# Accumulation-group start for the paired column blocks of the FFN input GEMM (seven-product Winograd path)

A Trainium2 kernel in Tile, reviewed for correctness before it was run.

## The reference

~~~python
import math
import jax, jax.numpy as jnp
from jax import lax
import numpy as np
D_MODEL = 2048
BATCH = 1
SEQ = 256
DEPTH = 2
HEAD_DIM = 128
N_RET_HEADS = D_MODEL // (2 * HEAD_DIM)
N_NA_HEADS = D_MODEL // (2 * HEAD_DIM)
N_DIFF_HEADS = D_MODEL // (2 * HEAD_DIM)
N_X_HEADS = 4
X_HEAD_DIM = 128
N_MEM = 256
GRID_W = 64
NA_WIN_ROWS = 8
NA_WIN_COLS = 16
RET_CHUNK = 128
ATTN_BLOCK = 128
FFN_HIDDEN = -((-8 * D_MODEL) // (3 * 256)) * 256
RMS_EPS = 1e-6
kernel_name = "hybrid_retention_na_diffattn_encoder"
def rms_norm(x, g):
    xf = x.astype(jnp.float32)
    y = xf * lax.rsqrt(jnp.mean(xf * xf, axis=-1, keepdims=True) + RMS_EPS)
    return (y * g.astype(jnp.float32)).astype(x.dtype)
def alibi_slopes(n):
    return 2.0 ** (-8.0 * jnp.arange(1, n + 1, dtype=jnp.float32) / n)
def chunk_retention(q, k, v, log_gamma, include_diag):
    b, h, s, d = q.shape
    dv = v.shape[-1]
    n = s // RET_CHUNK
    def to_chunks(t):
        return t.reshape(b, h, n, RET_CHUNK, t.shape[-1]).transpose(2, 0, 1, 3, 4)
    idx = jnp.arange(RET_CHUNK, dtype=jnp.float32)
    diff = idx[:, None] - idx[None, :]
    mask = (diff >= 0) if include_diag else (diff > 0)
    d_intra = jnp.where(mask, jnp.exp(log_gamma[:, None, None] * jnp.maximum(diff, 0.0)), 0.0)
    q_decay = jnp.exp(log_gamma[:, None] * (idx + 1.0))[:, :, None]
    k_decay = jnp.exp(log_gamma[:, None] * (RET_CHUNK - 1.0 - idx))[:, :, None]
    c_decay = jnp.exp(log_gamma * RET_CHUNK)[:, None, None]
    def step(state, qkv):
        qc, kc, vc = qkv
        scores = jnp.einsum('bhid,bhjd->bhij', qc, kc) * d_intra
        inner = jnp.einsum('bhij,bhje->bhie', scores, vc)
        cross = jnp.einsum('bhid,bhde->bhie', qc * q_decay, state)
        state = state * c_decay + jnp.einsum('bhjd,bhje->bhde', kc * k_decay, vc)
        return state, inner + cross
    state0 = jnp.zeros((b, h, d, dv), jnp.float32)
    _, out = lax.scan(step, state0, (to_chunks(q), to_chunks(k), to_chunks(v)))
    return out.transpose(1, 2, 0, 3, 4).reshape(b, h, s, dv)
def neighborhood_attention(q, k, v, rpb):
    b, h, s, d = q.shape
    rows = s // GRID_W
    wr = min(NA_WIN_ROWS, rows)
    qg = q.reshape(b, h, rows, GRID_W, d)
    kg = k.reshape(b, h, rows, GRID_W, d)
    vg = v.reshape(b, h, rows, GRID_W, d)
    col = jnp.arange(GRID_W)
    cs = jnp.clip(col - NA_WIN_COLS // 2, 0, GRID_W - NA_WIN_COLS)
    colidx = cs[:, None] + jnp.arange(NA_WIN_COLS)[None, :]
    dc_idx = colidx - col[:, None] + NA_WIN_COLS - 1
    scale = HEAD_DIM ** -0.5
    def row_fn(r):
        rs = jnp.clip(r - wr // 2, 0, rows - wr)
        krow = lax.dynamic_slice_in_dim(kg, rs, wr, axis=2)
        vrow = lax.dynamic_slice_in_dim(vg, rs, wr, axis=2)
        kw = krow[:, :, :, colidx, :]
        vw = vrow[:, :, :, colidx, :]
        qr = lax.dynamic_index_in_dim(qg, r, axis=2, keepdims=False)
        logits = jnp.einsum('bhcd,bhrcjd->bhcrj', qr, kw).astype(jnp.float32) * scale
        dr_idx = rs + jnp.arange(wr) - r + NA_WIN_ROWS - 1
        bias = rpb[:, dr_idx][:, :, dc_idx].astype(jnp.float32)
        logits = logits + bias.transpose(0, 2, 1, 3)[None]
        p = jax.nn.softmax(logits.reshape(b, h, GRID_W, wr * NA_WIN_COLS), axis=-1)
        p = p.reshape(b, h, GRID_W, wr, NA_WIN_COLS)
        return jnp.einsum('bhcrj,bhrcjd->bhcd', p, vw.astype(jnp.float32)).astype(v.dtype)
    out = lax.map(row_fn, jnp.arange(rows))
    return out.transpose(1, 2, 0, 3, 4).reshape(b, h, s, d)
def retention_na_mixer(h, w_in, dec_f, dec_b, ret_g, na_q_g, na_k_g, rpb, w_out):
    b, s, _ = h.shape
    proj = h @ w_in
    rq, rk, rv, rg, nq, nk, nv = jnp.split(proj, 7, axis=-1)
    def heads(t):
        return t.reshape(b, s, -1, HEAD_DIM).transpose(0, 2, 1, 3)
    f32 = jnp.float32
    rq = heads(rq).astype(f32)
    rk = heads(rk).astype(f32) * (HEAD_DIM ** -0.5)
    rv = heads(rv).astype(f32)
    lg_f = jax.nn.log_sigmoid(dec_f.astype(f32))
    lg_b = jax.nn.log_sigmoid(dec_b.astype(f32))
    fwd = chunk_retention(rq, rk, rv, lg_f, True)
    bwd = jnp.flip(chunk_retention(jnp.flip(rq, 2), jnp.flip(rk, 2), jnp.flip(rv, 2), lg_b, False), 2)
    ret = rms_norm(fwd + bwd, ret_g)
    ret = ret.transpose(0, 2, 1, 3).reshape(b, s, -1).astype(h.dtype) * jax.nn.silu(rg)
    na = neighborhood_attention(rms_norm(heads(nq), na_q_g), rms_norm(heads(nk), na_k_g), heads(nv), rpb)
    na = na.transpose(0, 2, 1, 3).reshape(b, s, -1)
    return jnp.concatenate([ret, na], axis=-1) @ w_out
def diff_attention_mixer(h, w_in, q_g, k_g, lq1, lk1, lq2, lk2, out_g, w_out, layer_idx):
    b, s, _ = h.shape
    f32 = jnp.float32
    proj = h @ w_in
    q, k, v = jnp.split(proj, 3, axis=-1)
    q = rms_norm(q.reshape(b, s, N_DIFF_HEADS, 2, HEAD_DIM), q_g).transpose(3, 0, 2, 1, 4)
    k = rms_norm(k.reshape(b, s, N_DIFF_HEADS, 2, HEAD_DIM), k_g).transpose(3, 0, 2, 1, 4)
    vf = v.reshape(b, s, N_DIFF_HEADS, 2 * HEAD_DIM).transpose(0, 2, 1, 3).astype(f32)
    lam_init = 0.8 - 0.6 * math.exp(-0.3 * layer_idx)
    lam = (jnp.exp(jnp.sum(lq1.astype(f32) * lk1.astype(f32)))
           - jnp.exp(jnp.sum(lq2.astype(f32) * lk2.astype(f32))) + lam_init)
    slopes = alibi_slopes(N_DIFF_HEADS)
    scale = HEAD_DIM ** -0.5
    nb = s // ATTN_BLOCK
    qb = q.reshape(2, b, N_DIFF_HEADS, nb, ATTN_BLOCK, HEAD_DIM).transpose(3, 0, 1, 2, 4, 5)
    key_pos = jnp.arange(s, dtype=f32)
    def block_fn(args):
        qblk, bi = args
        qpos = (bi * ATTN_BLOCK + jnp.arange(ATTN_BLOCK)).astype(f32)
        alibi = -slopes[:, None, None] * jnp.abs(qpos[:, None] - key_pos[None, :])
        logits = jnp.einsum('cbhqd,cbhkd->cbhqk', qblk, k).astype(f32) * scale + alibi
        p = jax.nn.softmax(logits, axis=-1)
        a = p[0] - lam * p[1]
        return jnp.einsum('bhqk,bhke->bhqe', a, vf)
    out = lax.map(block_fn, (qb, jnp.arange(nb)))
    out = out.transpose(1, 2, 0, 3, 4).reshape(b, N_DIFF_HEADS, s, 2 * HEAD_DIM)
    out = rms_norm(out, out_g) * (1.0 - lam_init)
    out = out.transpose(0, 2, 1, 3).reshape(b, s, -1).astype(h.dtype)
    return out @ w_out
def memory_cross_attention(h, m, w_q, w_kv, w_o, q_g, k_g):
    b, s, _ = h.shape
    nm = m.shape[1]
    q = rms_norm((h @ w_q).reshape(b, s, N_X_HEADS, X_HEAD_DIM), q_g)
    kv = (m @ w_kv).reshape(b, nm, 2, N_X_HEADS, X_HEAD_DIM)
    k = rms_norm(kv[:, :, 0], k_g)
    v = kv[:, :, 1]
    logits = jnp.einsum('bshd,bmhd->bhsm', q, k).astype(jnp.float32) * (X_HEAD_DIM ** -0.5)
    p = jax.nn.softmax(logits, axis=-1)
    o = jnp.einsum('bhsm,bmhd->bshd', p, v.astype(jnp.float32)).astype(h.dtype)
    return o.reshape(b, s, -1) @ w_o
def swiglu_ffn(h, w_in, w_out):
    g, u = jnp.split(h @ w_in, 2, axis=-1)
    return (jax.nn.silu(g) * u) @ w_out
def setup_inputs(seed: int = 0) -> dict:
    key = jax.random.key(seed)
    ks = list(jax.random.split(key, 32))
    n_even = (DEPTH + 1) // 2
    n_odd = DEPTH // 2
    f32 = jnp.float32
    def w(k, shape, fan_in):
        return jax.random.normal(k, shape, f32) * (fan_in ** -0.5)
    def gain(k, shape):
        return 1.0 + 0.02 * jax.random.normal(k, shape, f32)
    def small(k, shape, sc):
        return sc * jax.random.normal(k, shape, f32)
    ab_width = (N_RET_HEADS + N_NA_HEADS) * HEAD_DIM
    ab_in_cols = 4 * N_RET_HEADS * HEAD_DIM + 3 * N_NA_HEADS * HEAD_DIM
    c_width = N_DIFF_HEADS * 2 * HEAD_DIM
    x_width = N_X_HEADS * X_HEAD_DIM
    base_logit = jnp.asarray(np.log(2.0 ** (5 + np.arange(N_RET_HEADS)) - 1.0), f32)
    return {
        "x": jax.random.normal(ks[0], (BATCH, SEQ, D_MODEL), f32),
        "mem": jax.random.normal(ks[1], (BATCH, N_MEM, D_MODEL), f32),
        "norm_mix_g": gain(ks[2], (DEPTH, D_MODEL)),
        "norm_xattn_g": gain(ks[3], (DEPTH, D_MODEL)),
        "norm_mem_g": gain(ks[4], (DEPTH, D_MODEL)),
        "norm_ffn_g": gain(ks[5], (DEPTH, D_MODEL)),
        "w_in_ab": w(ks[6], (n_even, D_MODEL, ab_in_cols), D_MODEL),
        "ret_decay_fwd": base_logit[None] + small(ks[7], (n_even, N_RET_HEADS), 0.05),
        "ret_decay_bwd": base_logit[None] + small(ks[8], (n_even, N_RET_HEADS), 0.05),
        "ret_out_g": gain(ks[9], (n_even, HEAD_DIM)),
        "na_q_g": gain(ks[10], (n_even, HEAD_DIM)),
        "na_k_g": gain(ks[11], (n_even, HEAD_DIM)),
        "na_rpb": small(ks[12], (n_even, N_NA_HEADS, 2 * NA_WIN_ROWS - 1, 2 * NA_WIN_COLS - 1), 0.1),
        "w_out_ab": w(ks[13], (n_even, ab_width, D_MODEL), ab_width),
        "w_in_c": w(ks[14], (n_odd, D_MODEL, 3 * c_width), D_MODEL),
        "diff_q_g": gain(ks[15], (n_odd, HEAD_DIM)),
        "diff_k_g": gain(ks[16], (n_odd, HEAD_DIM)),
        "lambda_q1": small(ks[17], (n_odd, HEAD_DIM), 0.1),
        "lambda_k1": small(ks[18], (n_odd, HEAD_DIM), 0.1),
        "lambda_q2": small(ks[19], (n_odd, HEAD_DIM), 0.1),
        "lambda_k2": small(ks[20], (n_odd, HEAD_DIM), 0.1),
        "diff_out_g": gain(ks[21], (n_odd, 2 * HEAD_DIM)),
        "w_out_c": w(ks[22], (n_odd, c_width, D_MODEL), c_width),
        "w_xq": w(ks[23], (DEPTH, D_MODEL, x_width), D_MODEL),
        "w_xkv": w(ks[24], (DEPTH, D_MODEL, 2 * x_width), D_MODEL),
        "w_xo": w(ks[25], (DEPTH, x_width, D_MODEL), x_width),
        "xq_g": gain(ks[26], (DEPTH, X_HEAD_DIM)),
        "xk_g": gain(ks[27], (DEPTH, X_HEAD_DIM)),
        "w_ffn_in": w(ks[28], (DEPTH, D_MODEL, 2 * FFN_HIDDEN), D_MODEL),
        "w_ffn_out": w(ks[29], (DEPTH, FFN_HIDDEN, D_MODEL), FFN_HIDDEN),
    }
def reference(x, mem, norm_mix_g, norm_xattn_g, norm_mem_g, norm_ffn_g,
              w_in_ab, ret_decay_fwd, ret_decay_bwd, ret_out_g, na_q_g, na_k_g, na_rpb, w_out_ab,
              w_in_c, diff_q_g, diff_k_g, lambda_q1, lambda_k1, lambda_q2, lambda_k2, diff_out_g, w_out_c,
              w_xq, w_xkv, w_xo, xq_g, xk_g, w_ffn_in, w_ffn_out):
    for i in range(DEPTH):
        j = i // 2
        h = rms_norm(x, norm_mix_g[i])
        if i % 2 == 0:
            x = x + retention_na_mixer(h, w_in_ab[j], ret_decay_fwd[j], ret_decay_bwd[j], ret_out_g[j],
                                       na_q_g[j], na_k_g[j], na_rpb[j], w_out_ab[j])
        else:
            x = x + diff_attention_mixer(h, w_in_c[j], diff_q_g[j], diff_k_g[j], lambda_q1[j], lambda_k1[j],
                                         lambda_q2[j], lambda_k2[j], diff_out_g[j], w_out_c[j], i)
        m = rms_norm(mem, norm_mem_g[i])
        x = x + memory_cross_attention(rms_norm(x, norm_xattn_g[i]), m, w_xq[i], w_xkv[i], w_xo[i], xq_g[i], xk_g[i])
        x = x + swiglu_ffn(rms_norm(x, norm_ffn_g[i]), w_ffn_in[i], w_ffn_out[i])
    return x
_drawn_inputs = setup_inputs
def setup_inputs(seed=0):
    import zlib
    import numpy as np
    out = dict(_drawn_inputs(seed))
    spreads = {}
    factors = {'norm_xattn_g': 8.0,
     'norm_mem_g': 8.0,
     'norm_ffn_g': 2.709,
     'ret_out_g': 4.814,
     'na_q_g': 8.0,
     'na_k_g': 8.0,
     'na_rpb': 3.586,
     'diff_q_g': 6.288,
     'diff_k_g': 6.237,
     'diff_out_g': 5.873,
     'xq_g': 8.0,
     'xk_g': 8.0}
    for name, (base, spread) in spreads.items():
        noise = np.random.default_rng([zlib.crc32(name.encode()), seed]).standard_normal(out[name].shape)
        drawn = base * np.exp(spread * noise) if base else spread * noise
        out[name] = __import__('jax').numpy.asarray(drawn.astype(out[name].dtype))
    for name, factor in factors.items():
        out[name] = (out[name] * factor).astype(out[name].dtype)
    return out
~~~

## The kernel before

This version read memory that it had not written, or went out of bounds:

~~~text
RuntimeError: Attempt to read data for psum tensor acc0_5194 (id: 137) accessed memory that's potentially conflicting with
  - acc0_4570 (line 312, id: 129)
~~~

Parts that the change does not touch are left out, as marked.

~~~python
import math
from collections import deque
from contextlib import ExitStack
import concourse.bass as bass
import concourse.tile as tile
from concourse import mybir
from concourse._compat import with_exitstack
from concourse.masks import make_identity
F32 = mybir.dt.float32
F32R = mybir.dt.float32r
AF = mybir.ActivationFunctionType
ALU = mybir.AluOpType
AX = mybir.AxisListType
P = 128
D = 2048
T = 256
HD = 128
NB = 512
HID = 5632
EPS = 1e-6
SCALE = HD ** -0.5
LAM_INIT = 0.8 - 0.6 * math.exp(-0.3 * 1)
NEG = -1e30
LAND, MOVE = 2, 5
FFN_GROUPS = ((0, 4), (4, 8), (8, 11))
OPENING = {2: (2, 3), 4: (-1,), 6: (4, 5), 8: (-2,), 10: (6, 7), 12: (-3,), 14: (-4,)}
class Side:
    CAP = 5
# ... lines 29 to 36 left out
    def _step(self, task):
        task["on"] = True
        try:
            w = next(task["gen"])
            d, task["cond"] = w if isinstance(w, tuple) else (w, None)
            task["at"] = self.now + d
        except StopIteration:
# ... lines 44 to 72 left out
):
    nc = tc.nc
    def pool(name, bufs, **kw):
        return ctx.enter_context(tc.tile_pool(name=name, bufs=bufs, **kw))
# ... lines 77 to 93 left out
    x_sb = const.tile([P, 2, D], F32, name="x_sb")
# ... lines 95 to 97 left out
    gcol = const.tile([P, P + 11], F32, name="gcol")
    nc.scalar.dma_start(gcol, gains)
    xts = {}
    def load_xt(u):
        xts[u] = att.tile([P, 2, T], F32, tag="att", name="xt")
        nc.sync.dma_start(xts[u], x_t[:, 2 * u:2 * u + 2])
    load_xt(0)
    ident = const.tile([P, P], F32, name="ident")
    make_identity(nc, ident)
    mhalf = const.tile([P, 16], F32, name="mhalf")
    nc.gpsimd.memset(mhalf, -0.5)
    warm = const.tile([P, 1], F32, name="warm")
    nc.scalar.activation(warm, mhalf[:, 0:1], AF.Exp)
    tdiff = const.tile([P, 2, T], F32, name="tdiff")
# ... lines 112 to 114 left out
    wmask = const.tile([P, 64], F32, name="wmask")
# ... lines 116 to 120 left out
        nc.gpsimd.affine_select(hi_v, hi_v, pattern=[[-1, 48]], compare_op=ALU.is_ge,
                                fill=NEG, base=7 - 16, channel_multiplier=1)
    lg = const.tile([P, 16], F32, name="lg")
    nlg = const.tile([P, 16], F32, name="nlg")
    lam = const.tile([P, 1], F32, name="lam")
    c_ret, c_naq, c_nak, c_dq, c_dk, c_do, c_xq, c_xk = 0, 1, 2, 3, 4, 5, 7, 9
    hcol = gcol[:, P:]
    def gain(i, layer, k):
        c = i * 32 + layer * 16 + k
        return gcol[:, c:c + 1]
    def head_gain(c):
        return hcol[:, c:c + 1]
    def params():
        for c, n, f in ((c_naq, 1, SCALE), (c_dq, 1, SCALE), (c_xq, 2, SCALE), (c_do, 2, 1.0 - LAM_INIT)):
            nc.vector.tensor_scalar(hcol[:, c:c + n], hcol[:, c:c + n], f, None, op0=ALU.mult)
        return
        yield
    def decays():
        dec = sm.tile([P, 16], F32, name="dec")
        nc.scalar.dma_start(dec[:, 0:8], dec_f.broadcast_to([P, 8]))
        nc.scalar.dma_start(dec[:, 8:16], dec_b.broadcast_to([P, 8]))
        e_t = sm.tile([P, 16], F32, name="e_t")
        z_t = sm.tile([P, 16], F32, name="z_t")
        z2 = sm.tile([P, 16], F32, name="z2")
        pl = sm.tile([P, 16], F32, name="pl")
        nc.vector.scalar_tensor_tensor(out=e_t, in0=dec, scalar=-1.0, in1=dec, op0=ALU.mult, op1=ALU.min)
        nc.scalar.activation(e_t, e_t, AF.Exp)
        nc.vector.tensor_scalar(z_t, e_t, 2.0, None, op0=ALU.add)
        nc.vector.reciprocal(z_t, z_t)
        nc.vector.tensor_mul(z_t, z_t, e_t)
        nc.vector.tensor_mul(z2, z_t, z_t)
        nc.vector.tensor_scalar(pl, z2, 2.0 / 17.0, 2.0 / 15.0, op0=ALU.mult, op1=ALU.add)
        for n in (13, 11, 9, 7, 5, 3, 1):
            nc.vector.tensor_mul(pl, pl, z2)
            nc.vector.tensor_scalar(pl, pl, 2.0 / n, None, op0=ALU.add)
        nc.vector.tensor_mul(pl, pl, z_t)
        nc.vector.tensor_scalar(nlg, dec, -1.0, 0.0, op0=ALU.mult, op1=ALU.max)
        nc.vector.tensor_add(nlg, nlg, pl)
        nc.vector.tensor_scalar(lg, nlg, -1.0, None, op0=ALU.mult)
        return
        yield
    def lambdas():
        lrow = att.tile([P, 4, HD], F32, tag="att", name="lrow")
        for i, l in enumerate((lq1, lk1, lq2, lk2)):
            nc.scalar.dma_start(lrow[:, i, :], l.broadcast_to([P, HD]))
        lprod = att.tile([P, 2, HD], F32, tag="att", name="lprod")
        lsum = sm.tile([P, 2], F32, name="lsum")
        lr = lrow.rearrange("p (a b) d -> p a b d", b=2)
        nc.vector.tensor_tensor(lprod, lr[:, :, 0, :], lr[:, :, 1, :], op=ALU.mult)
        nc.vector.tensor_reduce(lsum, lprod, axis=AX.X, op=ALU.add)
        nc.scalar.activation(lsum, lsum, AF.Exp)
        nc.vector.scalar_tensor_tensor(out=lam, in0=lsum[:, 1:2], scalar=-1.0, in1=lsum[:, 0:1],
                                       op0=ALU.mult, op1=ALU.add)
        nc.vector.tensor_scalar(lam, lam, LAM_INIT, None, op0=ALU.add)
        return
        yield
    def pair(which, name):
        hi = big.tile([P, 16, T], F32R, tag=f"{which}h", name=f"{name}h")
        lo = big.tile([P, 16, T], F32R, tag=f"{which}l", name=f"{name}l")
        return hi, lo
    side = Side()
    K4 = (0, 512, 1024, 1536)
    KT4 = (0, 4, 8, 12)
    LOOK = 2
    def woven(nblocks, nu, early, lead=2):
        head = [(b, u) for b in range(lead) for u in range(early)]
        head += [(b, u) for b in range(lead) for u in range(early, nu)]
        return head + [(b, u) for b in range(lead, nblocks) for u in range(nu)]
    def by_rows(nblocks, lead):
        head = [(b, 2 * c + u) for c in range(4) for b in range(lead) for u in range(2)]
        return head + [(b, u) for b in range(lead, nblocks) for u in range(8)]
    def by_pairs(nblocks, lead):
        seq = by_rows(lead, lead) if lead else []
        for b in range(lead, nblocks, 2):
            std = [(b + x, 2 * c + h) for c in (1, 2, 3) for x in range(2) for h in range(2)]
            seq += std[:2]
            for p in range(7):
                seq += [(b, ("seven", p)), std[2 + p]]
            seq += std[9:]
        return seq
    plan = []
    def phase(w2, rows, cols, order=None):
        nu = 2 * len(rows)
        plan.append((w2, rows, cols, order or [(b, u) for b in range(len(cols)) for u in range(nu)]))
    four = tuple(b * NB for b in range(4))
    cols_ab = [c + gi * NB for gi in range(2) for c in (4096, 5120, 6144)]
    cols_ab += [c + gi * NB for gi in range(2) for c in (0, 1024, 2048)] + [3072, 3072 + NB]
    cols_c = [c + b * NB for b in range(4) for c in (0, 2048, 4096)]
    start = [(b, 2 * c + u) for c in range(4) for b in range(2) for u in range(2)]
    start += [(b, u) for b in range(2, len(cols_ab)) for u in range(8)]
    for layer in range(2):
        j = layer // 2
        if layer % 2 == 0:
            phase(w_in_ab[j], K4, cols_ab, start)
            phase(w_out_ab[j], (1024, 1536, 0, 512), four, woven(4, 8, 6))
        else:
            phase(w_in_c[j], K4, cols_c, woven(len(cols_c), 8, 6))
            phase(w_out_c[j], K4, four, woven(4, 8, 6))
        phase(w_xkv[layer], K4, (0,))
        phase(w_xq[layer], K4, (0,))
        phase(w_xkv[layer], K4, (NB,))
        phase(w_xo[layer], (0,), four, woven(4, 2, 1))
        for g0, g1 in FFN_GROUPS:
            n = 2 * (g1 - g0)
            cols = [c + b * NB for b in range(g0, g1) for c in (0, HID)]
            phase(w_ffn_in[layer], K4, cols, by_pairs(n, 4 if g0 == 0 else 0))
            phase(w_ffn_out[layer], tuple(b * NB for b in range(g0, g1)), four, woven(4, n, n - 2))
    units = [(i, b, u) for i, ph in enumerate(plan) for b, u in ph[3]]
    sevens = {}
    for n, (i, b, u) in enumerate(units):
        if u == ("seven", 0):
            sevens[n - 6], sevens[n - 4] = (i, b, 0), (i, b, 1)
    ahead = deque()
    raws = {}
    at = {"unit": 0, "phase": 0}
    seven_raw = {}
    def load_seven(i, b, x):
        w2, rows, cols, _ = plan[i]
        raw = seven_raw[x] = qk.tile([P, 4, NB], F32, tag=("qT", "kT")[x], name="raw7")
        nc.sync.dma_start(raw, w2[rows[0]:rows[0] + 512, cols[b + x]:cols[b + x] + NB].rearrange(
            "(k p) n -> p k n", p=P))
    def prepare_seven(p):
        (b11, b21), (b12, b22) = ((r[:, :, j] for j in range(2)) for r in (
            seven_raw[x].rearrange("p (h j) n -> p h j n", j=2) for x in range(2)))
        t1, t3, t2, t4 = b11, b12, b22, b21
        src = (b11, b22, b21, t1, t3, t2, t4)[p]
        wh = hip.tile([P, 2, NB], F32R, name="wh")
        wl = lop.tile([P, 2, NB], F32R, name="wl")
        nc.scalar.copy(wh, src)
        nc.vector.tensor_sub(wl, src, wh)
        if p == 0:
            nc.vector.tensor_sub(t1, b12, b11)
        elif p == 1:
            nc.vector.tensor_sub(t3, b22, b12)
        elif p == 3:
            nc.vector.tensor_sub(t2, b22, t1)
        elif p == 4:
            nc.vector.tensor_sub(t4, b21, t2)
        ahead.append((wh, wl))
        at["unit"] += 1
    def prepare():
        i, b, u = units[at["unit"]]
        if at["unit"] in sevens:
            load_seven(*sevens[at["unit"]])
        if isinstance(u, tuple):
            prepare_seven(u[1])
            return
        w2, rows, cols, _ = plan[i]
        c, h = u // 2, u % 2
        if (i, b, c) not in raws:
            raw = raws[i, b, c] = rawp.tile([P, 4, NB], F32, name="raw")
            src = w2[rows[c]:rows[c] + 512, cols[b]:cols[b] + NB].rearrange("(k p) n -> p k n", p=P)
            if at["unit"] == 0:
                nc.sync.dma_start(raw[:, 0:2], src[:, 0:2])
                load_xt(1)
                nc.sync.dma_start(raw[:, 2:4], src[:, 2:4])
            else:
                nc.sync.dma_start(raw, src)
            for what in OPENING.get(at["unit"], ()):
                (load_xt if what >= 0 else load_x)(what if what >= 0 else -1 - what)
        raw = raws[i, b, c]
        if h:
            del raws[i, b, c]
        wh = hip.tile([P, 2, NB], F32R, name="wh")
        wl = lop.tile([P, 2, NB], F32R, name="wl")
        for j in ((0, 1), (1, 2)) if at["unit"] == 0 else ((0, 2),):
            js, rs = slice(*j), slice(2 * h + j[0], 2 * h + j[1])
            nc.scalar.copy(wh[:, js], raw[:, rs])
            nc.vector.tensor_sub(wl[:, js], raw[:, rs], wh[:, js])
        ahead.append((wh, wl))
        at["unit"] += 1
    BANKS = (((ps_acc, "acc0"), (ps_acc, "acc1")) * 2, ((ps_t, "pt"),) * 2 + ((ps_a, "pa"),) * 2)
    def bank(place, name):
        return place[0].tile([P, NB], F32, tag=place[1], name=name)
    def gemm(kts, src, epi, gate=None, steps=1, wide=False, sums=None):
        hi, lo = src
        w2, rows, cols, order = plan[at["phase"]]
        at["phase"] += 1
        nu = 2 * len(rows)
        accs, left = {}, {}
        for b, u in order:
            side.drain((gate or {}).get(u, ()))
            pair = sums is not None and b >= (4 if wide else 0)
            home = (b // 2 + (not wide)) % 2
            if pair and b not in accs:
                accs[b] = [bank(BANKS[home][2 * (b % 2) + t], f"acc{t}") for t in range(2)]
                left[b] = 6
            elif b not in accs:
                pools = ((ps_acc, f"acc{t}") for t in range(2))
                if wide and b in (2, 3):
                    pools = ((ps_t, "pt"), (ps_t, "pt")) if b == 2 else ((ps_a, "pa"), (ps_a, "pa"))
                accs[b] = [q.tile([P, NB], F32, tag=tag, name=f"acc{t}") for t, (q, tag) in enumerate(pools)]
                left[b] = nu
            while len(ahead) <= LOOK and at["unit"] < len(units):
                prepare()
            wh, wl = ahead.popleft()
            if isinstance(u, tuple):
                seven(u[1], b, accs, (wh, wl), src, sums, BANKS[1 - home])
                continue
            acc = accs[b]
            first, left[b] = left[b] == nu, left[b] - 1
            last = left[b] == 0
            for t in range(2):
                ts = slice(t * P, (t + 1) * P)
                for j in range(2):
                    kt = kts[u // 2] + 2 * (u % 2) + j
                    nc.tensor.matmul(acc[t], lhsT=hi[:, kt, ts], rhs=wh[:, j], start=first and j == 0, stop=False)
                    nc.tensor.matmul(acc[t], lhsT=hi[:, kt, ts], rhs=wl[:, j], start=False, stop=False)
                    nc.tensor.matmul(acc[t], lhsT=lo[:, kt, ts], rhs=wh[:, j], start=False, stop=last and j == 1)
            if pair:
                combine(b, u)
            if last:
                epi(b, acc, *((combined[b % 2],) if pair else ()))
            side.pump(steps)
    pure, combined = {}, {}
    def seven(p, b, accs, weights, src, sums, places):
        wh, wl = weights
        name = ("p1", "p3", "p2", "p5", "p7", "p6", "p4")[p]
        if name in ("p1", "p5", "p7", "p6"):
            acc = pure[name] = bank(places[("p1", "p5", "p7", "p6").index(name)], name)
        else:
            acc = {"p2": accs[b][0], "p4": accs[b][1], "p3": accs[b + 1][0]}[name]
        for h in range(2):
            k, t = {"p1": (0, 0), "p2": (1, 0), "p4": (1, 1)}.get(name, (0, 0))
            if name in ("p1", "p2", "p4"):
                lh, ll = (x[:, 2 * h + k, t * P:(t + 1) * P] for x in src)
            else:
                lh, ll = (x[:, {"p5": 0, "p6": 1, "p7": 2, "p3": 3}[name]] for x in sums[h])
            own = name in pure
            nc.tensor.matmul(acc, lhsT=lh, rhs=wh[:, h], start=own and h == 0, stop=False)
            nc.tensor.matmul(acc, lhsT=lh, rhs=wl[:, h], start=False, stop=False)
            nc.tensor.matmul(acc, lhsT=ll, rhs=wh[:, h], start=False, stop=own and h == 1)
    def combine(b, u):
        def add(dst, acc, other):
            nc.vector.tensor_tensor(dst, acc, other, op=ALU.add)
        def new():
            return att.tile([P, NB], F32, tag="att", name="us")
        if (b % 2, u) == (1, 2):
            first = new()
            nc.scalar.copy(first, pure["p1"])
            combined[0] = [first]
        elif (b % 2, u) == (1, 5):
            u2, v = new(), new()
            add(u2, pure["p6"], combined[0][0])
            add(v, pure["p5"], u2)
            combined[0].append(u2)
            combined[1] = [v]
        elif (b % 2, u) == (0, 6):
            u3 = combined[0][1]
            add(u3, pure["p7"], u3)
            w = new()
            add(w, pure["p5"], u3)
            combined[1].append(w)
            pure.clear()
    def rsqrt_mean(dst, ss, n):
        w = dst.shape[-1] if len(dst.shape) == 2 else dst.shape[1] * dst.shape[2]
        nc.vector.tensor_scalar(dst, ss, 1.0 / n, EPS, op0=ALU.mult, op1=ALU.add)
        mh = mhalf[:, :w]
        if len(dst.shape) == 3:
            mh = mh.rearrange("p (a b) -> p a b", b=dst.shape[2])
        nc.gpsimd.tensor_tensor(dst, dst, mh, op=ALU.pow)
    def square_sum(dst, src):
        junk = sqp.tile([P, NB], F32, tag="sq", name="junk")
        nc.scalar.activation(junk, src, AF.Square, accum_out=dst)
    def turn(srcs, u):
        pt = ps_t.tile([P, 2, T], F32, tag="pt", name="pt")
        for j in range(2):
            for t in range(2):
                c = (2 * u + j) * P
                nc.tensor.transpose(pt[:, j, t * P:(t + 1) * P], srcs[t][:, c:c + P], ident)
        return pt
    def gained(dst, kt, src, g):
        hi, lo = dst[0][:, kt], dst[1][:, kt]
        nc.scalar.activation(hi, src, AF.Copy, scale=g)
        nc.vector.scalar_tensor_tensor(out=lo, in0=src, scalar=g, in1=hi.bitcast(F32),
                                       op0=ALU.mult, op1=ALU.subtract)
    def feed_turned(dst, u, src, gi, layer):
        for j in range(2):
            k = 2 * u + j
            gained(dst, k, src[:, j], gain(gi, layer, k))
    def feed_first(dst, u):
        feed_turned(dst, u, xts.pop(u), 0, 0)
        return
        yield
    def block_sums(srcs, b, ssr):
        for t in range(2):
            square_sum(ssr[0][:, t, b:b + 1], srcs[t])
        if b == 3:
            finish_rstd(ssr)
        return
        yield
    def finished(tasks):
        tasks = list(tasks)
        return lambda: all(t["done"] for t in tasks)
    def regroup(srcs, room=""):
        if room == "m8":
            both = m8.tile([P, 2, 4 * T], F32, tag="m8", name="zz")
            zt, zT = both[:, 0], both[:, 1]
        elif room:
            both = qk.tile([P, 2, 4 * T], F32, tag=room, name="zz")
            zt, zT = both[:, 0], both[:, 1]
        else:
            zt, zT = (vp.tile([P, 4 * T], F32, tag="v" + x, name="zz") for x in "hl")
        zt = zt.rearrange("p (j k t b) -> p j k t b", j=4, k=4, t=2)
        for t in range(2):
            nc.vector.transpose(zt[:, :, :, t], srcs[t].rearrange("p (k j a) -> p j k a", j=4, a=32))
        zd = dram.tile([4, 32, 4, T], F32, name="zd")
        nc.sync.dma_start(zd.rearrange("i a j n -> (i a) (j n)"), zt.rearrange("p j k t b -> p (j k t b)"))
        yield LAND
        for j in range(4):
            nc.gpsimd.dma_start(zT[32 * j:32 * j + 32].rearrange("a (i n) -> a i n", i=4),
                                zd[:, :, j].rearrange("i a n -> a i n"))
        yield MOVE - LAND
        return zT.rearrange("p (i k t b) -> p i k t b", i=4, k=4, t=2)
    def feed_turns(dst, b, u, srcs, gi, layer, ssr, sums):
        pt = turn(srcs, u)
        for j in range(2):
            k = 4 * b + 2 * u + j
            gained(dst, k, pt[:, j], gain(gi, layer, k))
        square_sum(ssr[0][:, u, b:b + 1], srcs[u])
        yield 0
        a = att.tile([P, 2, T], F32, tag="att", name="parts")
        for j in range(2):
            nc.scalar.activation(a[:, j], pt[:, j], AF.Copy, scale=gain(gi, layer, 4 * b + 2 * u + j))
        (a11, a21), (a12, a22) = ((a[:, j, t * P:(t + 1) * P] for t in range(2)) for j in range(2))
        s = att.tile([P, 4, P], F32, tag="att", name="sums")
        s1, s2, s3, s4 = (s[:, n] for n in range(4))
        nc.vector.tensor_tensor(s1, a21, a22, op=ALU.add)
        nc.vector.tensor_tensor(s2, s1, a11, op=ALU.subtract)
        nc.vector.tensor_tensor(s3, a11, a21, op=ALU.subtract)
        nc.vector.tensor_tensor(s4, a12, s2, op=ALU.subtract)
        sums[u] = tuple(pp.tile([P, 4, P], F32R, tag="p" + x, name="s" + x) for x in "hl")
        split(*sums[u], s)
    def feed(dst, b, srcs, gi, layer, ssr, room):
        for t in range(2):
            square_sum(ssr[0][:, t, b:b + 1], srcs[t])
        if b == 3:
            finish_rstd(ssr)
        zT = yield from regroup(srcs, room)
        for k in range(4):
            g = gain(gi, layer, 4 * b + k)
            hi, lo = (x[:, 4 * b + k].rearrange("p (t i b) -> p t i b", t=2, i=4) for x in dst)
            src = zT[:, :, k].rearrange("p i t b -> p t i b")
            nc.scalar.activation(hi, src, AF.Copy, scale=g)
            for t in range(2):
                nc.vector.scalar_tensor_tensor(out=lo[:, t], in0=src[:, t], scalar=g, in1=hi[:, t].bitcast(F32),
                                               op0=ALU.mult, op1=ALU.subtract)
    def feed_x(dst, b, gi, layer, ssr, room=""):
        return [side.add(feed(dst, b, x_block(b), gi, layer, ssr, room))] * 2
    def split(hi, lo, src):
        nc.scalar.copy(hi, src)
        nc.vector.tensor_sub(lo, src, hi)
    def product(out, lhs, rhs, start, stop):
        (lh, ll), (rh, rl) = lhs, rhs
        nc.tensor.matmul(out, lhsT=lh, rhs=rh, start=start, stop=False)
        nc.tensor.matmul(out, lhsT=lh, rhs=rl, start=False, stop=False)
        nc.tensor.matmul(out, lhsT=ll, rhs=rh, start=False, stop=stop)
    def part(pair, *index):
        return tuple(x[(slice(None),) + index] for x in pair)
    def gained_pair(dst, src, g):
        hi, lo = dst
        nc.scalar.activation(hi, src, AF.Copy, scale=g)
        dims = "p a b -> p (a b)"
        nc.vector.scalar_tensor_tensor(
            out=lo.rearrange(dims), in0=src.rearrange(dims), scalar=g, in1=hi.bitcast(F32).rearrange(dims),
            op0=ALU.mult, op1=ALU.subtract)
    def evac(acc, rstd):
        zs = []
        for t in range(2):
            z = zp.tile([P, NB], F32, tag="z", name="z")
            nc.scalar.activation(z, acc[t], AF.Copy, scale=rstd[0][:, t:t + 1])
            zs.append(z)
        return zs
    def heads_T(zs, dst, g):
        for u in range(2):
            pt = turn(zs, u)
            gained_pair(part(dst, slice(2 * u, 2 * u + 2)), pt, g)
            if u == 0:
                yield 0
    def head_sums(srcs):
        ss = sm.tile([P, 2, 4], F32, name="ss")
        for t in range(2):
            sq = sqp.tile([P, NB], F32, tag="sq", name="sq")
            nc.scalar.activation(sq, srcs[t], AF.Square)
            nc.vector.tensor_reduce(ss[:, t, :], sq.rearrange("p (h d) -> p h d", d=HD), axis=AX.X, op=ALU.add)
        return ss
    def head_scale(dst, src, rr, t):
        nc.vector.tensor_tensor(dst.rearrange("p (h d) -> p h d", d=HD), src.rearrange("p (h d) -> p h d", d=HD),
                                rr[:, t, :].unsqueeze(2).broadcast_to([P, 4, HD]), op=ALU.mult)
    def turned(name):
        both = qk.tile([P, 2, 4, T], F32R, tag=name, name=name)
        return both[:, 0], both[:, 1]
    def normed_T(acc, rstd, gc, name, wait=4):
        r1, r2 = rstd
        ss = head_sums(acc)
        rr = sm.tile([P, 2, 4], F32, name="rr")
        nc.vector.tensor_tensor(ss, ss, r2.unsqueeze(2).broadcast_to([P, 2, 4]), op=ALU.mult)
        rsqrt_mean(rr, ss, HD)
        nc.vector.tensor_tensor(rr, rr, r1.unsqueeze(2).broadcast_to([P, 2, 4]), op=ALU.mult)
        zs = []
        for t in range(2):
            z = zp.tile([P, NB], F32, tag="z", name="z")
# ... lines 523 to 532 left out
    def tokens(acc, rstd):
        d = tuple(vp.tile([P, 2, NB], F32, name="v" + x).bitcast(F32R) for x in "hl")
# ... lines 535 to 541 left out
    def plain_tokens(acc, rstd):
        d = vp.tile([P, 2, NB], F32, name="vh")
# ... lines 544 to 546 left out
    def scores(lhs, rhs, h):
        ps = ps_a.tile([P, 2, T], F32, tag="pa", name="pa_s")
# ... lines 549 to 551 left out
    def att_pair(src):
        d = tuple(pp.tile([P, 2, T], F32R, name="p" + x) for x in "hl")
        split(*d, src)
        return d
    def softmax_exp(src, pr):
        mx = sm.tile([P, 2], F32, name="mx")
        se = sm.tile([P, 2], F32, name="se")
        rc = sm.tile([P, 2], F32, name="rc")
# ... lines 560 to 564 left out
    def transpose_p(pr):
        pt = ps_t.tile([P, 2, T], F32, tag="pt", name="pt")
# ... lines 567 to 570 left out
    def attend(g, h, dst, kt, bias=None):
        ps = scores(g["q"], g["k"], h)
        pr = att.tile([P, 2, T], F32, tag="att", name="pr")
        if bias is not None:
            bv = bias[:, h].rearrange("p t (r c) -> p (t r) c", c=64)
            nc.vector.tensor_tensor(bv, bv, wmask.unsqueeze(1).broadcast_to([P, 8, 64]), op=ALU.add)
            nc.vector.tensor_tensor(pr, ps, bias[:, h], op=ALU.add)
        rc = softmax_exp(ps if bias is None else pr, pr)
        for t in range(2):
            nc.vector.tensor_scalar(pr[:, t], pr[:, t], rc[:, t:t + 1], None, op0=ALU.mult)
# ... lines 581 to 584 left out
        po = ps_a.tile([P, T], F32, tag="pa", name="pa_o")
# ... lines 586 to 588 left out
    def na_bias(j, gi, g, behind=None):
        bias = g["bias"] = m8.tile([P, 4, 2, T], F32, tag="m8", name="bias")
# ... lines 591 to 599 left out
    def ret_head(g, h, hd):
        dm = att.tile([P, 2, T], F32, tag="att", name="dm")
# ... lines 602 to 610 left out
        po = ps_a.tile([P, 2, HD], F32, tag="pa", name="pa_r")
# ... lines 612 to 617 left out
        if g["n"] == 4:
            ro = [g["ro"][:, t, :] for t in range(2)]
            ss = head_sums(ro)
            rr = sm.tile([P, 2, 4], F32, name="rr")
# ... lines 622 to 629 left out
    def retention_na(j, hT, rstd, oT, gate):
# ... lines 631 to 633 left out
        def epi(b, acc):
            if b < 12:
                gi, part = b // 3, b % 3
                g = groups[gi]
                if gi < 2:
                    if part == 0:
                        g["q"], g["tq"] = normed_T(acc, rstd, c_naq + j, "qT")
                    elif part == 1:
# ... lines 642 to 645 left out
                        if gi == 0:
                            groups[1]["tb"] = side.add(na_bias(j, 1, groups[1]), cond=finished(heads))
                    else:
                        g["v"] = tokens(acc, rstd)
                elif part == 0:
                    side.drain(small)
                    g["q"], g["tq"] = plain_T(acc, rstd, "qT", 1.0)
                elif part == 1:
                    g["k"], g["tk"] = plain_T(acc, rstd, "kT", SCALE)
                    if gi == 2:
                        ro = m8.tile([P, 2, 2, NB], F32, tag="m8", name="ro")
                        groups[2]["ro"], groups[3]["ro"] = ro[:, 0], ro[:, 1]
                    g["tasks"] = [side.add(ret_head(g, h, (gi - 2) * 4 + h), cond=prepared(g)) for h in range(4)]
                else:
                    g["v"] = plain_tokens(acc, rstd)
            else:
# ... lines 662 to 665 left out
                for t in range(2):
                    sg = zp.tile([P, NB], F32, tag="z", name="sg")
# ... lines 668 to 674 left out
    def diff_head(g, hh, h, j, oT):
        slope = 2.0 ** (-8.0 * (h + 1) / 8)
        prs = []
        for m in range(2):
            ps = scores(g["q"], g["k"], 2 * hh + m)
            pr = att.tile([P, 2, T], F32, tag="att", name="pr")
# ... lines 681 to 696 left out
        po = ps_a.tile([P, 2, T], F32, tag="pa", name="pa_d")
# ... lines 698 to 701 left out
        do = att.tile([P, 2, T], F32, tag="att", name="do")
        ss = sm.tile([P, 2], F32, name="ssd")
        rr = sm.tile([P, 2], F32, name="rrd")
        for t in range(2):
            junk = sqp.tile([P, NB], F32, tag="sq", name="junk")
# ... lines 707 to 711 left out
        pt = ps_t.tile([P, 2, T], F32, tag="pt", name="pt")
# ... lines 713 to 717 left out
    def diff_attention(j, hT, rstd, oT, gate):
        groups = [{} for _ in range(4)]
        def epi(i, acc):
# ... lines 721 to 724 left out
            elif part == 1:
                g["k"], g["tk"] = normed_T(acc, rstd, c_dk + j, "kT")
                g["tasks"] = [side.add(diff_head(g, hh, 2 * b + hh, j, oT), cond=prepared(g)) for hh in range(2)]
            else:
                g["v"] = tokens(acc, rstd)
        gemm(KT4, hT, epi, gate=gate)
# ... lines 731 to 733 left out
    def new_ss(name):
        return (sm.tile([P, 2, 4], F32, name=name), sm.tile([P, 2], F32, name=name + "r"),
                sm.tile([P, 2], F32, name=name + "q"))
# ... lines 737 to 746 left out
    which = "AB"
    hT = pair(which[0], "hT")
    ssr = new_ss("ssx")
    tasks = [side.add(feed_first(hT, u), 2 * u - 2, lambda u=u: u in xts) for u in range(8)]
# ... lines 751 to 756 left out
    mssr = (const.tile([P, 2, 4], F32, name="ssm"), const.tile([P, 2], F32, name="ssmr"),
            const.tile([P, 2], F32, name="ssmq"))
    for layer in range(2):
        j = layer // 2
        A, B = which
        oT = pair(B, "oT")
        if layer % 2 == 0:
            gate = retention_na(j, hT, ssr[1:], oT, gate)
            kts = (8, 12, 0, 4)
        else:
            nc.vector.scalar_tensor_tensor(out=tabs, in0=tdiff, scalar=-1.0, in1=tdiff, op0=ALU.mult, op1=ALU.max)
            gate = diff_attention(j, hT, ssr[1:], oT, gate)
            kts = KT4
        mT = pair(A, "mT")
        m_v = mem[0].rearrange("(t p) d -> p t d", p=P)
        def mem_block(b):
            if layer == 0:
                mb = [att.tile([P, NB], F32, tag="att", name="mb") for _ in range(2)]
                for t in range(2):
                    nc.sync.dma_start(mb[t], m_v[:, t, b * NB:(b + 1) * NB])
            mts = [att.tile([P, 2, T], F32, tag="att", name="mt") for _ in range(2)]
# ... lines 778 to 789 left out
        side.drain(mtasks)
        hT = pair(B, "hTx")
        ssr = new_ss("ssx")
        tasks = [t for b in range(4) for t in feed_x(hT, b, 1, layer, ssr, ("", "", "qT", "m8")[b])]
# ... lines 794 to 802 left out
        xo = m8.tile([P, 2, 4, T], F32R, tag="m8", name="xo")
        xo = (xo[:, 0], xo[:, 1])
        heads = [side.add(attend(g, h, xo, h), cond=prepared(g)) for h in range(4)]
        gemm(KT4, mT, epi_v, steps=2)
        hT = pair(B, "hTf")
        ssr = new_ss("ssx")
        tasks = []
        sums = {}
        def epi_xo(b, acc):
            add_x(acc, b)
            if b == 0:
                tasks.extend(side.add(feed_turns(hT, b, u, x_block(b), 3, layer, ssr, sums), u) for u in range(2))
            else:
                tasks.extend(feed_x(hT, b, 3, layer, ssr, ("", "", "qT", "kT")[b]))
        gemm((0,), xo, epi_xo, gate={0: heads[:2], 1: heads[2:]}, steps=2)
# ... lines 818 to 823 left out
        for g0, g1 in FFN_GROUPS:
            aT = pair(A, "aT")
            n = g1 - g0
            sgs, atasks = {}, []
            def epi_in(i, acc, more=None):
# ... lines 829 to 834 left out
                if i % 2 == 0:
                    sgs[blk] = [zp.tile([P, NB], F32, tag="z", name="sg") for _ in range(2)]
# ... lines 837 to 848 left out
            if last and layer == 0:
                hN = pair(B, "hT")
                ssn = new_ss("ssx")
                tasks = []
# ... lines 853 to 864 left out
_INS = ["x", "mem", "x_t", "mem_t", "gains",
# ... lines 866 to 868 left out
def kernel(**inputs):
# ... lines 870 to 881 left out
    for name in _INS:
# ... lines 883 to 887 left out
        args.append(nc.dram_tensor(f"in_{name}", a.shape, mybir.dt.from_np(a.dtype), kind="ExternalInput").ap())
    args.append(nc.dram_tensor("out_0", (1, T, D), F32, kind="ExternalOutput").ap())
# ... lines 890 to 894 left out
~~~

## The change

In the FFN input projection, gate and up column blocks are taken in pairs. The first 512 rows of each pair are computed with seven Winograd products instead of eight, and the other 1536 rows run as six ordinary half-units per block. A paired block therefore begins with six ordinary units left, not `nu`. The change derives `first` from that count, so the first ordinary matmul on each paired accumulator opens its PSUM group with `start` and everything after it accumulates.

~~~diff
--- before.py
+++ after.py
@@ -317,9 +317,9 @@
             if isinstance(u, tuple):
                 seven(u[1], b, accs, (wh, wl), src, sums, BANKS[1 - home])
                 continue
             acc = accs[b]
-            first, left[b] = left[b] == nu, left[b] - 1
+            first, left[b] = left[b] == (6 if pair else nu), left[b] - 1
             last = left[b] == 0
             for t in range(2):
                 ts = slice(t * P, (t + 1) * P)
                 for j in range(2):
~~~

## The check

The check is the build for the chip, then a run in the instruction-level simulator with its race detector on. The run must end, and the outputs must be finite and agree with the reference within bounds. The ways it can end:

A. it passes
B. a data race: two accesses to the same memory (SBUF, PSUM or DRAM) that nothing orders, a PSUM bank conflict among them
C. a semaphore race: a wait that different increments can meet, or an increment or clear that is not ordered with a wait and can change what the wait sees
D. deadlock or hang: instructions wait on each other for ever, whether the build finds the cycle, the simulator stops, or the run times out
E. NaN or inf turns up in an output or on the way
F. wrong values: finite, but they differ from the reference by more than the check allows
G. a read of memory that was never written or still holds another tile's data, or an access out of bounds
H. the build refuses the kernel: no space, an operand or instruction that the hardware rules do not allow, or a check of the builder such as low-precision accumulation
I. the chip stops the program with an error

## The review, before the run

**Opening of the groups (the changed line).** Paired blocks get `left[b] = 6` while `nu` is 8, so `left[b] == nu` was never true for them. Their accumulators began with `start=False` on a bank last used by `acc0_4570`. Now `left[b] == (6 if pair else nu)` is true exactly once per block. The parse is a tuple of the comparison and `left[b] - 1`, as intended. Lead blocks of the wide GEMM have `pair` false and `left = nu`, so they are unchanged. Each `acc[t]` is `[P, NB]` fp32, which is one full bank. The PSUM page says a group start clears the whole bank over the quadrants written, so no other group is disturbed.

**Do the seven products land after the start?** `by_pairs` emits (b,2), (b,3), s0, (b+1,2), s1, (b+1,3), s2, (b,4), s3, (b,5), s4, (b+1,4), s5, (b+1,5), s6, (b,6), (b,7), (b+1,6), (b+1,7).
- s1 is p3 into `accs[b + 1][0]`, opened one step earlier by (b+1,2).
- s2 (p2) and s6 (p4) go into `accs[b]`, opened by (b,2).
- `seven` does not touch `left`, so `last` falls on (b,7) and (b+1,7), after every extra product.
- p1, p5, p7 and p6 open with `start=own and h == 0` and close at `h == 1`.

**Reads of the pure products.** `combine` at (b+1,2) reads p1, written at s0. At (b+1,5) it reads p6 (s5) and p5 (s3). At (b,6) it reads p7 (s4) and p5. All are emitted before their reads, and Tile orders them. `epi` for b runs at (b,7), after `combined[0]` is complete. `combined[1]` gains `w` at (b,6), before (b+1,7). The in-place `add(u3, pure["p7"], u3)` follows `v`, which needed the old u2.

**Banks.** `acc0`, `acc1`, `pt` and `pa`, with two tiles of each live at once, make eight banks. A pair's accumulators take one home of four and its pure products take the other. The next pair swaps homes after `combine` and `epi` have been emitted. The earlier version already reached an execution-time read error, so slot assignment had been resolved, and a start flag adds no tile.

**Algebra.** `feed_turns` forms s1 = a21+a22, s2 = s1−a11, s3 = a11−a21 and s4 = a12−s2. `prepare_seven` makes t1 = b12−b11, t3 = b22−b12, t2 = b22−t1 and t4 = b21−t2, each written over an operand already consumed.
- C11 = p1 + p2.
- C12 = p1+p6+p5 + p3.
- C21 = p1+p6+p7 + p4, where the flipped sign of t4 makes this a plus.
- C22 = p1+p6+p7+p5.

These match `combined` and the destinations in `seven`. The K halves agree: `(h j)` selects k-tile 2h+j, and `sums[h]` comes from `feed_turns` with u = h.

**`raw7` reuse.** A pair spans 19 units, with s0 at offset 2 and s6 at offset 14. The next loads sit at offsets 15 and 17, after the last use. Both halves arrive before s0.

**Engine rules.** Each combining add has one PSUM input and one SBUF input, all starting at partition 0. No GpSimd instruction touches these banks.

**Numerics.** One Winograd level on a quarter of K, with hi/lo three-term products, costs a small factor in rounding. The recombination is fp32. No large cancellation appears, since the sums stay within about twice the operands' spread.

**Least trust.** The omitted body of `epi_in` must add `more` exactly once per token half. It is not shown, and the earlier run stopped at the first pair, so this code may never have executed. The tolerance against the extra rounding is the second unknown.

Chances: A 79, B 3, C 1, D 2, E 1, F 7, G 5, H 1, I 1.

Forecast: A

## The result

The version gave wrong values.

~~~text
output 0 (1, 256, 2048): relative error 9.314e-01 (under 2e-2 is asked for); farthest at (0, 104, 187): -42.64536666870117 for 22.735261917114258
~~~

## The repair

A later version passed the same check. Against the failing version:

~~~diff
--- before.py
+++ after.py
@@ -234,19 +234,19 @@
     raws = {}
     at = {"unit": 0, "phase": 0}
     seven_raw = {}
     def load_seven(i, b, x):
         w2, rows, cols, _ = plan[i]
         raw = seven_raw[x] = qk.tile([P, 4, NB], F32, tag=("qT", "kT")[x], name="raw7")
         nc.sync.dma_start(raw, w2[rows[0]:rows[0] + 512, cols[b + x]:cols[b + x] + NB].rearrange(
             "(k p) n -> p k n", p=P))
     def prepare_seven(p):
-        (b11, b21), (b12, b22) = ((r[:, :, j] for j in range(2)) for r in (
+        (b11, b21), (b12, b22) = ([r[:, :, j] for j in range(2)] for r in (
             seven_raw[x].rearrange("p (h j) n -> p h j n", j=2) for x in range(2)))
         t1, t3, t2, t4 = b11, b12, b22, b21
         src = (b11, b22, b21, t1, t3, t2, t4)[p]
         wh = hip.tile([P, 2, NB], F32R, name="wh")
         wl = lop.tile([P, 2, NB], F32R, name="wl")
         nc.scalar.copy(wh, src)
         nc.vector.tensor_sub(wl, src, wh)
         if p == 0:
             nc.vector.tensor_sub(t1, b12, b11)
@@ -436,19 +436,19 @@
         pt = turn(srcs, u)
         for j in range(2):
             k = 4 * b + 2 * u + j
             gained(dst, k, pt[:, j], gain(gi, layer, k))
         square_sum(ssr[0][:, u, b:b + 1], srcs[u])
         yield 0
         a = att.tile([P, 2, T], F32, tag="att", name="parts")
         for j in range(2):
             nc.scalar.activation(a[:, j], pt[:, j], AF.Copy, scale=gain(gi, layer, 4 * b + 2 * u + j))
-        (a11, a21), (a12, a22) = ((a[:, j, t * P:(t + 1) * P] for t in range(2)) for j in range(2))
+        (a11, a21), (a12, a22) = ([a[:, j, t * P:(t + 1) * P] for t in range(2)] for j in range(2))
         s = att.tile([P, 4, P], F32, tag="att", name="sums")
         s1, s2, s3, s4 = (s[:, n] for n in range(4))
         nc.vector.tensor_tensor(s1, a21, a22, op=ALU.add)
         nc.vector.tensor_tensor(s2, s1, a11, op=ALU.subtract)
         nc.vector.tensor_tensor(s3, a11, a21, op=ALU.subtract)
         nc.vector.tensor_tensor(s4, a12, s2, op=ALU.subtract)
         sums[u] = tuple(pp.tile([P, 4, P], F32R, tag="p" + x, name="s" + x) for x in "hl")
         split(*sums[u], s)
     def feed(dst, b, srcs, gi, layer, ssr, room):
~~~

## Which parts matter

Each of these was run through the same check:

- only the part of the repair at lines 243 to 243 (from `(b11, b21), (b12, b22) = ((r[:, :, j] for j in range(2)) for r in (`) of the failing version: gave wrong values ("output 0 (1, 256, 2048): relative error 9.096e-01 (under 2e-2 is asked for); farthest at (0, 193, 1184): 31.504650115966797 for -33.645076751708984")
- only the part of the repair at lines 445 to 445 (from `(a11, a21), (a12, a22) = ((a[:, j, t * P:(t + 1) * P] for t in range(2`) of the failing version: gave wrong values, as before

## Why

The fault is in two unpackings of nested generator expressions, neither of them on the changed line. In `prepare_seven`:

`(b11, b21), (b12, b22) = ((r[:, :, j] for j in range(2)) for r in (`

Python unpacks the outer generator first, so both inner generators exist before either is run. An inner generator does not store `r`. It looks `r` up when it is consumed, and by then `r` is the second view, `seven_raw[1]`. So `b11` and `b12` are the same memory, and `b21` and `b22` are the same memory. The tile loaded as `seven_raw[0]`, the first column block of the pair, is never read.

`feed_turns` makes the same slip with `j`: `(a11, a21), (a12, a22) = ((a[:, j, t * P:(t + 1) * P] for t in range(2)) for j in range(2))`. When the inner generators run, `j` is 1, so `a11` is `a12` and `a21` is `a22`.

In the true names B11 to B22, call the shared weight views X (starting as B12) and Y (starting as B22). In the order of `p`:

- p = 0: the source is X = B12 where B11 was meant. Then `nc.vector.tensor_sub(t1, b12, b11)` is X − X, so X becomes 0.
- p = 1: the source is Y = B22, which is right. Then `t3` = Y − X writes B22 into X.
- p = 2: the source is Y = B22 where B21 was meant.
- p = 3: the source is X = B22 where B12 − B11 was meant. Then `t2` = Y − X makes Y 0.
- p = 4: the source is X = B22 where B22 − B12 was meant. `t4` = Y − Y is 0.
- p = 5 and p = 6: the source is Y = 0.

On the other side, with the true A12 and A22, the sums become s1 = 2·A22, s3 = A12 − A22 and s4 = 2·A12 − 2·A22. Products p1, p2 and p4 take their left operand from `src`, so those operands are right.

The recombination, leaving out the hi/lo split, then gives these shares of the first 512 rows:

- C11 = A11·B12 + A12·B22, which is the other column block's share.
- C12 = A11·B12 + 2·A12·B22, with one term doubled.
- C21 = A11·B12 + A12·B22 − A22·B22, where A21·B11 + A22·B21 was due.
- C22 = A11·B12 + A12·B22 + A22·B22, where A21·B12 + A22·B22 was due.

All four are finite and all four are wrong, in every block that takes the seven-product path. Every byte read has been written, and writing a view over itself is legal, so the build, the race detector and the memory checks have nothing to report. Only the comparison does, at 9.314e-01.

The repair puts brackets on the inner expressions. A list is built while the outer generator stands at that item, so `r` and `j` have the right values. This cures the fault rather than hiding it.

The runs of parts show that both lines are needed. With the weight line alone the error is 9.096e-01, with another farthest element. With the sums line alone the values are still wrong. Other generators such as `s1, s2, s3, s4 = (s[:, n] for n in range(4))` are flat, are consumed as they yield, and are untouched.

The change to `first` is not the cause. The passing version keeps it. The preceding version stopped at the unopened accumulator, so its wrong operands never reached the comparison.

The evidence does not settle how much of the error each slip contributes, and no intermediate value was printed. The traced values above come from the code, not from a run.

## On a chip

The chip would give the same kind of wrong output, because the wrong views are fixed in Python when the kernel is traced and go into the instructions as operands. This rests on the code; nothing was run on a chip.

## The review in hindsight

The review went wrong in "Algebra". It wrote "`prepare_seven` makes t1 = b12−b11, t3 = b22−b12, t2 = b22−t1 and t4 = b21−t2, each written over an operand already consumed", and likewise "`feed_turns` forms s1 = a21+a22". Both take the eight names at face value. The lines that bind them were printed in full, and the review checked the index layout ("`(h j)` selects k-tile 2h+j") without evaluating the unpacking.

Executing the unpacking by hand would have shown it. The outer generator is exhausted first, so `r` is `seven_raw[1]` and `j` is 1 when the inner generators run. A count of readers over the traced instructions would also have shown the weight slip: no operand ever comes from `seven_raw[0]`.

The review noted that "this code may never have executed", which was the right warning, but it pointed the distrust at the omitted body of `epi_in`.

It was right about the changed line: `first` is true once per paired block, and the passing version keeps that line. Its order of products, bank homes and slot reuse were not contradicted by any run.

## What to carry to other kernels

When a change lets a kernel get past an early failure, evaluate the code behind that failure as if it were new, including the Python that builds the operands. Where nested generator expressions are unpacked into several names, an inner one whose element expression uses the outer loop variable sees that variable's last value; use a list inside. Check that names meant as separate operands are separate memory and that every loaded tile has a reader, because aliased views can be legal to the builder and the race detector, and here they showed as wrong values alone.
